# Latent attention, windowed pooling and gates with seven-product block projections

A Trainium2 kernel in Tile, and a series of changes to it. Each change is traced through the code, then its result is given.

Every instruction is first recorded as an `Op` in a `Plan`, which takes its dependencies from the overlap of the boxes that views read and write; `issue` then emits the ops in a scheduled order. Operands are split into a high and a low F32R part, and a product of two of them is three matmuls per chunk into PSUM. A `Pair` forms two output blocks by a seven-product scheme on 2×2 blocks: `ORDER` names the operands of each index, `run` accumulates them in the banks `a`, `b` and `c`, and the quarters `c11` to `c22` are combined from these banks. `step_on` loads items two ahead and calls the steps of the next pair's `preps` through `tick` between the products. SBUF tiles share slots by tag (45 "t", two "wh", two "wl"), and results such as `d_d`, `gp_d`, `gate_d` and `y_d` pass through DRAM.

## The inputs

The reference program's inputs, by name, type and shape:

~~~text
x: float32 [1, 1024, 1024]
norm_in: float32 [1024]
w_in: float32 [1024, 4256]
q_norm: float32 [384]
w_uq: float32 [384, 8, 96]
kv_norm: float32 [256]
w_ukv: float32 [256, 8, 128]
pool_w: float32 [4, 128, 128]
pool_scale: float32 [512]
w_branch_attn: float32 [512, 1024]
w_branch_pool: float32 [512, 1024]
w_out: float32 [1024, 1024]
norm_final: float32 [1024]
~~~

## The kernel

This version passes the check below. Parts that the changes do not touch are left out, as marked.

~~~python
from contextlib import ExitStack
import concourse.bass as bass
import concourse.tile as tile
from concourse import mybir
from concourse._compat import with_exitstack
from concourse.masks import make_identity
F32 = mybir.dt.float32
F32R = mybir.dt.float32r
AF = mybir.ActivationFunctionType
ALU = mybir.AluOpType
AX = mybir.AxisListType
P = 128
T = 1024
D = 1024
EPS = 1e-6
HEADS = 8
QK_DIM = 96
Q_RANK = 384
KV_RANK = 256
N_BG = 4
WARM = 8
SLOTS = {"t": 45, "wr": 1, "wh": 2, "wl": 2, "go": 2, "oa": 2, "s": 2, "p": 2, "o": 1, "f": 1}
PSUM = "spof"
class Buf:
    def __init__(self, make, tag):
        self.make, self.tag, self.real = make, tag, None
        self.writes, self.reads = [], []
        self.users = 0
        self.placed = None
    def get(self):
        if self.real is None:
            self.real = self.make()
        return self.real
class View:
    def __init__(self, buf, p0, p1, c0, c1, conv=()):
        self.buf, self.box, self.conv = buf, (p0, p1, c0, c1), conv
    def __getitem__(self, key):
        p0, p1, c0, c1 = self.box
        ps, cs = key
        a, b, _ = ps.indices(p1 - p0)
        c, d, _ = cs.indices(c1 - c0)
        return View(self.buf, p0 + a, p0 + b, c0 + c, c0 + d, self.conv)
    @property
    def n(self):
        return self.box[3] - self.box[2]
    def via(self, f):
        return View(self.buf, *self.box, self.conv + (f,))
    def f32(self):
        return self.via(lambda a: a.bitcast(F32))
    def ap(self):
        p0, p1, c0, c1 = self.box
        a = self.buf.get()[p0:p1, c0:c1]
        for f in self.conv:
            a = f(a)
        return a
def real(x):
    return x.ap() if isinstance(x, View) else x
class Op:
    __slots__ = ("eng", "emit", "cost", "need", "outs", "prio", "bufs", "end", "left", "start", "bytes")
def _hit(a, b):
    return a[0] < b[1] and b[0] < a[1] and a[2] < b[3] and b[2] < a[3]
class Plan:
    def __init__(self):
        self.ops = []
        self.bufs = {}
    def add(self, eng, emit, cost, reads, writes, nbytes=0):
        op = Op()
        op.eng, op.emit, op.cost, op.bytes = eng, emit, cost, nbytes
        op.prio = len(self.ops)
        need = {}
        op.bufs = []
        for v, w in [(v, False) for v in reads] + [(v, True) for v in writes]:
            if not isinstance(v, View):
                continue
            b = v.buf
            for box, o in b.writes:
                if o is not op and _hit(box, v.box):
                    need[id(o)] = o
            if w:
                for box, o in b.reads:
                    if o is not op and _hit(box, v.box):
                        need[id(o)] = o
            if b not in op.bufs:
                op.bufs.append(b)
                b.users += 1
            (b.writes if w else b.reads).append((v.box, op))
        op.need = list(need.values())
        op.outs = []
        op.end = None
        op.left = len(op.need)
        for o in op.need:
            o.outs.append(op)
        self.ops.append(op)
    LAT = {("PE", "PE"): 0, ("DMA", "PE"): 0.0}
    def order(self):
        free = {t: [0.0] * n for t, n in SLOTS.items()}
        turn = {t: [] for t in SLOTS}
        seen = set()
# ... lines 99 to 167 left out
    def issue(self):
        for op in self.order():
            op.emit()
# ... lines 171 to 192 left out
):
    nc = tc.nc
    ctx.enter_context(tc.manual_schedule())
    cp = ctx.enter_context(tc.tile_pool(name="cp", bufs=1))
    tp = ctx.enter_context(tc.tile_pool(name="tp", bufs=1))
    pp = ctx.enter_context(tc.tile_pool(name="pp", bufs=1, space=bass.MemoryType.PSUM))
    plan = Plan()
    uid = [0]
    def buf(tag, cols, dt, name):
        uid[0] += 1
        nm = f"{name}_{uid[0]}"
        pool = pp if tag in PSUM else tp
        b = Buf(lambda: pool.tile([P, cols], dt, tag=tag, bufs=SLOTS[tag], name=nm), tag)
        b.nm = name
        return View(b, 0, P, 0, cols)
    def const(cols, dt, name):
        b = Buf(lambda: cp.tile([P, cols], dt, name=name), None)
        return View(b, 0, P, 0, cols)
    def dram(rows, name):
        b = Buf(lambda: tc.dram_tile([rows, T], F32, name=name), None)
        return View(b, 0, rows, 0, T)
    def t32(name):
        return buf("t", T, F32, name)
    def tr(name):
        return buf("t", T, F32R, name)
    def psum(v):
        return isinstance(v, View) and v.buf.tag is not None and v.buf.tag in PSUM
    def views(*xs):
        return [x for x in xs if isinstance(x, View)]
    def mms(seq, onto=False):
        def emit():
            kw = {"skip_group_check": True} if onto else {}
            for o, a, b, s, e in seq:
                nc.tensor.matmul(real(o), real(a), real(b), start=s, stop=e, **kw)
        cost = sum(max(60.0, 13.0 + b.n / 2.4) for _, _, b, _, _ in seq)
        plan.add("PE", emit, cost, [x for m in seq for x in m[1:3]], [m[0] for m in seq])
    def transposes(seq):
        def emit():
            for o, a in seq:
                nc.tensor.transpose(real(o), real(a), real(ident))
        plan.add("PE", emit, 109.0 * len(seq), [m[1] for m in seq] + [ident], [m[0] for m in seq])
    def act(o, x, func, scale=1.0, bias=None, acc=None):
        def emit():
            kw = {} if bias is None else {"bias": real(bias)}
            if acc is not None:
                kw["accum_out"] = real(acc)
            nc.scalar.activation(real(o), real(x), func, scale=real(scale), **kw)
        c = 0.8333 * x.n + (52 if psum(x) else 94)
        c += 93 * len(views(scale, bias, acc))
        plan.add("ACT", emit, c, views(x, scale, bias), views(o, acc))
    def acopy(o, x):
        plan.add(
            "ACT",
            lambda: nc.scalar.copy(real(o), real(x)),
            0.8333 * x.n + (52 if psum(x) else 94),
            [x],
            [o],
        )
    def tt(o, a, b, op, eng="DVE"):
        e = nc.vector if eng == "DVE" else nc.gpsimd
        c = 1.2 * a.n + 70 if eng == "DVE" else 2.7 * a.n + 150
        plan.add(eng, lambda: e.tensor_tensor(real(o), real(a), real(b), op), c, [a, b], [o])
    def ts(o, a, s1, s2, op0, op1=None, eng="DVE"):
        e = nc.vector if eng == "DVE" else nc.gpsimd
        if eng == "POOL":
            c = 1.0 * a.n + 90
        elif psum(a):
# ... lines 260 to 262 left out
        def emit():
            if op1 is None:
                e.tensor_scalar(real(o), real(a), real(s1), None, op0)
            else:
                e.tensor_scalar(real(o), real(a), real(s1), real(s2), op0, op1)
        plan.add(eng, emit, c, views(a, s1, s2), [o])
    def stt(o, a, s, b, op0, op1):
        c = 1.0417 * a.n + 68 + 62 * len(views(s))
        plan.add(
            "DVE",
            lambda: nc.vector.scalar_tensor_tensor(real(o), real(a), real(s), real(b), op0, op1),
            c,
            views(a, s, b),
            [o],
        )
    def recip(o, a):
        plan.add("DVE", lambda: nc.vector.reciprocal(real(o), real(a)), 8.333 * a.n + 67, [a], [o])
    def vcopy(o, a, eng="DVE"):
        e = nc.vector if eng == "DVE" else nc.gpsimd
        plan.add(eng, lambda: e.tensor_copy(real(o), real(a)), 0.521 * a.n + 68, [a], [o])
    def negmax(o, a):
        plan.add(
            "DVE",
            lambda: nc.vector.tensor_reduce(real(o), real(a), axis=AX.X, op=ALU.max, negate=True),
            1.0417 * a.n + 66,
            [a],
            [o],
        )
    def shuffle(o, a):
        swap = [(i + 16) % 32 for i in range(32)]
        plan.add(
            "DVE", lambda: nc.vector.stream_shuffle(real(o), real(a), swap), 1.0417 * a.n + 68, [a], [o]
        )
    def memset(o, val):
        plan.add("POOL", lambda: nc.gpsimd.memset(real(o), val), 0.85 * o.n + 40, [], [o])
    def dma(o, x):
        v = o if isinstance(o, View) else x
        p0, p1, c0, c1 = v.box
        plan.add(
            "SP",
            lambda: nc.sync.dma_start(real(o), real(x)),
            450,
            views(x),
            views(o),
            (p1 - p0) * (c1 - c0) * 4,
        )
    def split(h, l, x, eng="DVE"):
        acopy(h, x)
        tt(l, x, h.f32(), ALU.subtract, eng)
    def split_tile(x):
        h, l = tr("hi"), tr("lo")
        split(h, l, x)
        return h, l
    class Acc:
        def __init__(self, kind):
            if kind == "s":
                t = buf("s", T, F32, "ps")
                self.halves = [t[:, :512], t[:, 512:]]
                self.spans = [(t, 0, T)]
            else:
                self.halves = [buf(c, 512, F32, "pb") for c in kind]
                self.spans = [(t, 512 * i, 512 * i + 512) for i, t in enumerate(self.halves)]
    KINDS = ["s", "s", "pp", "of"]
    kind_at = [0]
    def next_acc():
        k = KINDS[kind_at[0] % 4]
        kind_at[0] += 1
        return Acc(k)
    def halves(hl):
        return [tuple((v[:, :512], v[:, 512:]) for v in pair) for pair in hl]
    def prod(acc, wh, wl, mov):
        n = len(mov)
        for k, (xh, xl) in enumerate(mov):
            seq = []
            for a, b, f, l in ((wh, xh, k == 0, False), (wh, xl, False, False), (wl, xh, False, k == n - 1)):
                for h in range(2):
                    seq.append((acc.halves[h], a[k], b[h], f, l))
            mms(seq)
# ... lines 341 to 343 left out
    warm = const(1, F32, "warm")
    act(warm, ones, AF.Square)
    vec = const(17, F32, "vec")
    dma(vec, vecs)
    gin = [vec[:, k : k + 1] for k in range(8)]
    gq = [vec[:, 8 + k : 9 + k] for k in range(3)]
    gkv = [vec[:, 11 + k : 12 + k] for k in range(2)]
    pscale = [vec[:, 13 + k : 14 + k] for k in range(4)]
    plan.add("POOL", lambda: make_identity(nc, real(ident)), 500, [], [ident])
    icount = const(16, F32, "icount")
    eps = const(1, F32, "eps")
    memset(eps, EPS)
    zero = buf("wl", 1024, F32R, "zero")[:, :512]
    plan.add("DVE", lambda: nc.vector.memset(real(zero.f32()), 0.0), 300, [], [zero])
    small = const(256, F32, "small")
    small_at = [0]
    def cell(n=1):
        a = small_at[0]
        small_at[0] += n
        return small[:, a : a + n]
    ring = {}
    def cell_of(tag, n, i):
        if (tag, i % n) not in ring:
            ring[tag, i % n] = cell()
        return ring[tag, i % n]
    kr_d = [dram(32, f"kr_d{i}") for i in range(2)]
    qr_d = [[dram(P, f"qr_d{t}{i}") for i in range(2)] for t in range(2)]
    qn_d = [[dram(P, f"qn_d{p}{i}") for i in range(2)] for p in range(4)]
    kn_d = [[dram(P, f"kn_d{p}{i}") for i in range(2)] for p in range(4)]
    gate_d = [dram(P, f"gate_d{t}") for t in range(16)]
    gp_d = [dram(P, f"gp_d{t}") for t in range(4)]
    d_d = [dram(P, f"d_d{t}") for t in range(4)]
    y_d = [dram(P, f"y_d{t}") for t in range(4)]
    ma_d = [dram(P, f"ma_d{t}") for t in range(8)]
    raw_tag = ["wr"]
    class Item:
        def __init__(self, src, width, kt, run):
            self.src, self.width, self.run, self.kt = src, width, run, kt
            self.tag = raw_tag[0]
        def load(self):
            if self.src is None:
                return
            self.raw = buf(self.tag, 1024, F32, "wr")
            n = self.kt * self.width
            o = self.raw[:, :n]
            if self.kt > 1:
                o = o.via(lambda a: a.rearrange("p (k c) -> p k c", k=self.kt))
            dma(o, self.src)
        def split(self):
            if self.src is None:
                return
            n = self.kt * self.width
            h = buf("wh", 1024, F32R, "wh")[:, :n]
            l = buf("wl", 1024, F32R, "wl")[:, :n]
            split(h, l, self.raw[:, :n])
            w = self.width
            self.h = [h[:, k * w : k * w + w] for k in range(self.kt)]
            self.l = [l[:, k * w : k * w + w] for k in range(self.kt)]
    class KrItem(Item):
        def split(self):
            t = buf("wh", 1024, F32R, "wh")[:, :512]
            k3 = lambda a: a.rearrange("p (k c) -> p k c", k=8)
            r = self.raw[:, :256].via(k3)
            hi = t.via(lambda a: k3(a)[:, :, 0:32])
            lo = t.via(lambda a: k3(a)[:, :, 32:64])
            acopy(hi, r)
            plan.ops[-1].cost = 310
            tt(lo, r, hi.f32(), ALU.subtract)
            plan.ops[-1].cost = 335
            self.h = [t[:, 64 * k : 64 * k + 64] for k in range(8)]
    items = []
    at = [0]
    def add(src, width, kt, run):
        items.append(Item(src, width, kt, run))
    def step(n=1):
        for _ in range(n):
            i = at[0]
            at[0] += 1
            if i + 1 < len(items):
                items[i + 1].split()
            if i + 2 < len(items):
                items[i + 2].load()
            items[i].run(items[i])
    xs = []
    sums = {}
    def add_square(key, sq):
        if key in sums:
            tt(sums[key], sums[key], sq, ALU.add, "POOL")
        else:
            sums[key] = sq
    pre = buf("f", 512, F32, "pre")
    for _ in range(WARM):
        mms([(pre, zero[:, :P], zero, True, True)])
        plan.ops[-1].cost = 427
    zq_acc = [Acc("s"), Acc("s"), Acc("pp")]
    def start_loads(k):
        w = t32("wq")
        x = t32("x")
        for a in range(0, T, 512 if k == 0 else T):
            b = a + (512 if k == 0 else T)
            dma(x[:, a:b], xT[k][:, a:b])
            if a == 0:
                dma(w[:, :Q_RANK], w_q[k])
        return w, x
    raws = [start_loads(k) for k in range(3)]
    for k in range(8):
        w, x = raws[k]
        wh, wl = buf("wh", 1024, F32R, "wqh"), buf("wl", 1024, F32R, "wql")
        xa, xb = tr("xa"), tr("xb")
        if k < 4:
            xs.append(((xa[:, :512], xb[:, :512]), (xa[:, 512:], xb[:, 512:])))
            step_n = 512
        else:
            xs.append(((xa[:, :512], xa[:, 512:]), (xb[:, :512], xb[:, 512:])))
            step_n = T
        for a in range(0, T, step_n):
            c = slice(a, a + step_n)
            h, l = (xs[k][0][a // 512], xs[k][1][a // 512]) if k < 4 else (xa, xb)
            act(h, x[:, c], AF.Copy, scale=gin[k])
            if a == 0:
                if k == 0:
                    vcopy(wh[:, :Q_RANK], w[:, :Q_RANK])
                    tt(wl[:, :Q_RANK], w[:, :Q_RANK], wh[:, :Q_RANK].f32(), ALU.subtract)
                else:
                    split(wh[:, :Q_RANK], wl[:, :Q_RANK], w[:, :Q_RANK])
            stt(l, x[:, c], gin[k], h.f32(), ALU.mult, ALU.subtract)
        if k + 3 < 8:
            raws.append(start_loads(k + 3))
        h, l = xs[k]
        for a, b, f, e in ((wh, h, k == 0, False), (wh, l, False, False), (wl, h, False, k == 7)):
            for hf in range(2):
                mms([(zq_acc[c].halves[hf], a[:, 128 * c : 128 * c + 128], b[hf], f, e) for c in range(3)])
    v_tok, r_tok = cell(8), cell(8)
    for i in range(8):
        xt = t32("xt")
        dma(xt, xr[128 * i : 128 * i + 128, :])
        act(xt, xt, AF.Square, acc=v_tok[:, i : i + 1])
    for j in range(16):
        memset(icount[:, j : j + 1], 1.0 / (j + 1))
    cos, sin = t32("cos"), t32("sin")
    state = {}
    def evac_latent(acc, g, key):
        z, sq = t32("z"), t32("zsq")
        for ps, a, b in acc.spans:
            act(sq[:, a:b], ps, AF.Square)
            ts(z[:, a:b], ps, g, None, ALU.mult)
        add_square(key, sq)
        return z
    def col_sum(key):
        acc = next_acc()
        sq = sums.pop(key)
        mms([(acc.halves[0][:, c : c + 1], sq[:, 128 * c : 128 * c + 128], ones, True, True) for c in range(8)])
        plan.ops[-1].cost = 16 * 107
        return acc.halves[0][:, 0:8]
    def inv_sqrt(o, x):
        act(o, x, AF.Sqrt)
        recip(o, o)
    def spread(t):
        acc = next_acc()
        transposes(
            [
                (
                    acc.halves[c // 4][:, 128 * (c % 4) : 128 * (c % 4) + 128],
                    t[:, c : c + 1].via(lambda a: a.to_broadcast([P, P])),
                )
                for c in range(8)
            ]
        )
        return acc
    f_tok = {"q": cell(8), "kv": cell(8)}
    zq, zkv = [], []
    def norm_tok(key, cs, ce):
        f = f_tok[key]
        a = col_sum(key)
        ts(f, v_tok, ce, None, ALU.mult)
        stt(f, a, cs, f, ALU.mult, ALU.add)
        inv_sqrt(f, f)
    def latent(z, facc):
        for ps, a, b in facc.spans:
            tt(z[:, a:b], z[:, a:b], ps, ALU.mult)
        return split_tile(z)
    def run_zkv(j):
        def run(it):
# ... lines 527 to 571 left out
    def scaled(acc):
        t = t32("g")
        for ps, a, b in acc.spans:
            tt(t[:, a:b], ps, state["r"][:, a:b], ALU.mult)
        return t
    def silu(t):
        s = t32("sig")
        act(s, t, AF.Sigmoid)
        tt(t, t, s, ALU.mult, "POOL")
        return t
    def run_gattn(j):
        def run(it):
            acc = next_acc()
            prod(acc, it.h, it.l, xs)
            if j == 0:
                f = spread(f_tok["kv"])
                state["ckv"] = [latent(z, f) for z in zkv]
            gates.append(silu(scaled(acc)))
        return run
    heads = []
    shared = {}
    def make_slots():
        heads.append({n: tr(n) for n in ("qh", "ql", "kh", "kl")})
    def dress_slots(d):
        mask = t32("mask")
        dma(mask[0:64, :], mask_t)
        dma(d["qh"][96:128, :].f32(), mask[0:32, :])
        dma(d["kh"][96:128, :].f32(), mask[32:64, :])
        memset(d["ql"][96:128, :].f32(), 0.0)
        memset(d["kl"][96:128, :].f32(), 0.0)
        dma(d["kh"][64:96, :].f32(), kr_d[0])
        dma(d["kl"][64:96, :].f32(), kr_d[1])
    def load_rope(h):
        d = heads[h % 2]
        j = 32 * (h % 4)
        for x, n in enumerate("hl"):
            dma(d["q" + n][64:96, :].f32(), qr_d[h // 4][x][j : j + 32, :])
    def load_head(h):
        d = heads[h % 2]
        p, r = h // 2, 64 * (h % 2)
        load_rope(h)
        for x, n in enumerate("hl"):
            dma(d["q" + n][0:64, :].f32(), qn_d[p][x][r : r + 64, :])
            dma(d["k" + n][0:64, :].f32(), kn_d[p][x][r : r + 64, :])
    def run_up(p, which, first):
        def run(it):
            acc = next_acc()
# ... lines 619 to 678 left out
    for j in range(2):
        add(w_z[j], 128, 8, run_zkv(j))
    items.append(KrItem(w_kr, 32, 8, run_kr))
    for j in range(2):
        add(w_z[2 + j], 128, 8, run_gattn(j))
# ... lines 684 to 693 left out
    for j in range(2, 4):
        add(w_z[2 + j], 128, 8, run_gattn(j))
    n_pre = len(items)
    def run_gate(t):
        def run(it):
            for h in range(2):
                c = slice(512 * h, 512 * h + 512)
                ps = buf("f", 512, F32, "pf")
                for k, (xh, xl) in enumerate(xs):
                    mms(
                        [
                            (ps, it.h[k], xh[h], k == 0, False),
                            (ps, it.h[k], xl[h], False, False),
                            (ps, it.l[k], xh[h], False, k == 7),
                        ]
                    )
                g = buf("go", 512, F32, "go")
                tt(g, ps, state["r"][:, c], ALU.mult)
                dma(gate_d[t][:, c], g)
        return run
    for t in range(N_BG):
        add(w_z[14 + t], 128, 8, run_gate(t))
    ys = []
    yp = [None] * 4
    merged = [None] * 8
    wo = [None] * 8
    gl = {}
    B = {
        "b11": [(xs[k][0][0], xs[k][1][0]) for k in range(4)],
        "b21": [(xs[4 + k][0][0], xs[4 + k][1][0]) for k in range(4)],
        "b22": [(xs[4 + k][0][1], xs[4 + k][1][1]) for k in range(4)],
    }
    lft, rgt = slice(0, 512), slice(512, T)
    x_again = {}
    def load_x(k):
        a, b = t32("xa"), t32("xb")
        dma(a, xT[k])
        dma(b, xT[4 + k])
        x_again[k] = (a, b)
    def put(name, v):
        t = tr(name)
        h, l = t[:, :512], t[:, 512:]
        split(h, l, v)
        B.setdefault(name, []).append((h, l))
    def block_sums(k):
        a, b = x_again.pop(k)
        tt(a[:, lft], a[:, rgt], a[:, lft], ALU.subtract)
        ts(a[:, lft], a[:, lft], gin[k], None, ALU.mult)
        act(a[:, rgt], a[:, rgt], AF.Copy, scale=gin[k])
        put("t1", a[:, lft])
        stt(a[:, rgt], b[:, rgt], gin[4 + k], a[:, rgt], ALU.mult, ALU.subtract)
        stt(b[:, rgt], b[:, rgt], gin[4 + k], a[:, lft], ALU.mult, ALU.subtract)
        put("t2", b[:, rgt])
        put("t3", a[:, rgt])
        stt(b[:, lft], b[:, lft], gin[4 + k], b[:, rgt], ALU.mult, ALU.subtract)
        put("t4", b[:, lft])
    class Pair(Item):
        ORDER = (("A11", "b11"), ("S2", "t2"), ("S1", "t1"), ("S3", "t3"), ("A12", "b21"), ("A22", "t4"), ("S4", "b22"))
        def __init__(self, i, posts, eng, beside=()):
            self.i, self.posts, self.eng, self.beside = i, posts, eng, dict(beside)
            self.src = w_z[i]
        def load(self):
            self.q = {}
            for e in range(2):
                raw = t32("wr")
                dma(raw.via(lambda a: a.rearrange("p (k c) -> p k c", k=8)), w_z[self.i + e])
                self.q[f"A{e + 1}1"], self.q[f"A{e + 1}2"] = raw[:, lft], raw[:, rgt]
        def operand(self, name):
            j = len(self.ops)
            t = buf(("wh", "t", "wl", "t", "wh", "t", "wl")[j], T, F32R, "wp")
            split(t[:, lft], t[:, rgt], self.q[name])
            self.ops[name] = [(t[:, 128 * k : 128 * k + 128], t[:, 512 + 128 * k : 640 + 128 * k]) for k in range(4)]
        def both(self, name, a, b, op, home):
            o = self.q[home]
            tt(o, self.q[a], self.q[b], op)
            self.q[name] = o
        def preps(self):
            self.ops = {}
            S, A = ALU.subtract, ALU.add
            return [
                lambda: (self.operand("A11"), self.operand("A22")),
                lambda: (self.both("S1", "A21", "A22", A, "A22"), self.both("S3", "A11", "A21", S, "A21")),
                lambda: (self.both("S2", "S1", "A11", S, "A11"), self.operand("S2")),
                lambda: self.operand("S1"),
                lambda: self.operand("S3"),
                lambda: self.operand("A12"),
                lambda: (self.both("S4", "A12", "S2", S, "A12"), self.operand("S4")),
            ]
        def product(self, bank, which, first):
            if which + 2 in self.beside:
                self.beside[which + 2].load()
            if which + 1 in self.beside:
                self.beside[which + 1].split()
            if which in self.beside:
                self.beside[which].go(self)
            a, b = self.ORDER[which]
            for k, ((ah, al), (bh, bl)) in enumerate(zip(self.ops[a], B[b])):
                mms(
                    [
                        (bank, ah, bh, first and k == 0, False),
                        (bank, ah, bl, False, False),
                        (bank, al, bh, False, k == 3),
                    ],
                    onto=not first,
                )
        def run(self, it, tick):
            s = buf("s", T, F32, "ps")
            a, c = s[:, lft], s[:, rgt]
            r = state["r"]
            o1, o2 = t32("z"), t32("z")
            c11, c12, c21, c22 = o1[:, lft], o1[:, rgt], o2[:, lft], o2[:, rgt]
            self.product(a, 0, True)
            acopy(c21, a)
            tick()
            b = buf("p", 512, F32, "pb")
            self.product(b, 1, True)
            tt(c12, b, c21, ALU.add)
            tick()
            self.product(c, 2, True)
            tt(c22, c, c21, ALU.add)
            tick()
            self.product(b, 3, False)
            tt(c22, b, c22, ALU.add)
            tt(c22, c22, r[:, rgt], ALU.mult, self.eng)
            tick()
            self.product(a, 4, False)
            tt(c11, a, r[:, lft], ALU.mult)
            tick()
            self.product(b, 5, False)
            tt(c21, b, c21, ALU.add)
            tt(c21, c21, r[:, lft], ALU.mult, self.eng)
            self.posts[1](o2)
            tick()
            self.product(c, 6, False)
            tt(c12, c, c12, ALU.add)
            tt(c12, c12, r[:, rgt], ALU.mult, self.eng)
            self.posts[0](o1)
            tick()
    loaded, ready = [0], [0]
    def step_on(n):
        for _ in range(n):
            i = at[0]
            at[0] += 1
            it = items[i]
            pair = isinstance(it, Pair)
            while loaded[0] < min(i + 3, len(items)):
                items[loaded[0]].load()
                loaded[0] += 1
            todo = []
            while ready[0] < min(i + 2, len(items)):
                nxt = items[ready[0]]
                ready[0] += 1
                todo += nxt.preps() if isinstance(nxt, Pair) else [nxt.split]
            tick = lambda: todo and todo.pop(0)()
            if pair:
                it.run(it, tick)
                while todo:
                    tick()
            else:
                while todo:
                    tick()
                it.run(it)
    def run_direct(t):
        def run(it):
            acc = next_acc()
            prod(acc, it.h, it.l, xs)
            gl[t] = scaled(acc)
            act(gl[t], gl[t], AF.Sigmoid)
        return run
    def run_branch_a(t):
        def run(it):
            if t < N_BG:
                gl[t] = t32("gate")
                dma(gl[t], gate_d[t])
                act(gl[t], gl[t], AF.Sigmoid)
            acc = next_acc()
            prod(acc, it.h, it.l, halves(ys))
            g = gl.pop(t)
# ... lines 872 to 878 left out
        return run
    def spill_silu(dst):
        def f(o):
            dma(dst, silu(o))
        return f
    def spill_sigmoid(dst):
        def f(o):
            act(o, o, AF.Sigmoid)
            dma(dst, o)
        return f
    def windows(g):
        def f(u):
            w = 2 << g
            cur = u
            sh = 1
            while sh < w:
                nxt = t32("win")
                tt(nxt[:, sh:], cur[:, sh:], cur[:, : T - sh], ALU.add, "POOL")
                vcopy(nxt[:, :sh], cur[:, :sh], "POOL")
                cur = nxt
                sh *= 2
            tt(cur[:, : w - 1], cur[:, : w - 1], icount[:, : w - 1], ALU.mult)
            tt(cur[:, : w - 1], cur[:, : w - 1], u[:, : w - 1], ALU.subtract)
            stt(cur[:, w - 1 :], cur[:, w - 1 :], 1.0 / w, u[:, w - 1 :], ALU.mult, ALU.subtract)
            dma(d_d[g], cur)
        return f
    class PoolItem(Item):
        def __init__(self, g):
            super().__init__(w_p if g == 0 else None, 128, 4, self.go)
            self.g = g
        def load(self):
            super().load()
            self.d, self.y = t32("d"), t32("gp")
            dma(self.d, d_d[self.g])
            dma(self.y, gp_d[self.g])
        def split(self):
            super().split()
            if self.g == 0:
                shared["pw"] = (self.h, self.l)
            self.ds = split_tile(self.d)
        def go(self, it):
            g = self.g
            acc = Acc("of")
            ph, pl = (v[g] for v in shared["pw"])
            prod(acc, [ph], [pl], halves([self.ds]))
            for ps, a, b in acc.spans:
                stt(self.y[:, a:b], ps, pscale[g], self.y[:, a:b], ALU.mult, ALU.mult)
            dma(y_d[g], self.y)
    class BranchItem(Item):
        def __init__(self, t):
            super().__init__(w_bp[t], 128, 4, self.go)
            self.t = t
        def load(self):
            super().load()
            self.g, self.m = t32("gate"), t32("ma")
            dma(self.g, gate_d[8 + self.t])
            dma(self.m, ma_d[self.t])
        def split(self):
            super().split()
            if self.t == 0:
                for g in range(4):
                    y = t32("y")
                    dma(y, y_d[g])
                    yp[g] = split_tile(y)
        def go(self, it):
            t, g = self.t, self.g
            raw = t32("wo")
            dma(raw, w_o[t])
            acc = next_acc()
            prod(acc, it.h, it.l, halves(yp))
            wo[t] = split_tile(raw)
            for ps, a, b in acc.spans:
                tt(g[:, a:b], ps, g[:, a:b], ALU.mult)
            tt(g, g, self.m, ALU.add, "DVE" if t == 7 else "POOL")
            merged[t] = split_tile(g)
    direct = list(range(N_BG, 8))
    for t in direct[:2]:
        add(w_z[14 + t], 128, 8, run_direct(t))
    raw_tag[0] = "t"
    for t in range(8):
        add(w_ba[t], 128, 4, run_branch_a(t))
        if t % 2 == 1 and len(direct) > 2 + t // 2:
            u = direct[2 + t // 2]
            add(w_z[14 + u], 128, 8, run_direct(u))
    for g in (0, 2):
        items.append(Pair(10 + g, (spill_silu(gp_d[g]), spill_silu(gp_d[g + 1])), "DVE"))
        items.append(Pair(6 + g, (windows(g), windows(g + 1)), "DVE"))
    pool = [PoolItem(g) for g in range(4)]
    for t, beside in ((8, ()), (10, [(2, pool[0]), (4, pool[1])]), (12, [(2, pool[2]), (4, pool[3])]), (14, ())):
        items.append(Pair(14 + t, (spill_sigmoid(gate_d[t]), spill_sigmoid(gate_d[t + 1])), "POOL", beside))
    for t in range(8):
        items.append(BranchItem(t))
    items[0].load()
    dma(cos, cos_t)
    dma(sin, sin_t)
    items[0].split()
    items[1].load()
    step(n_pre)
    dress_slots(heads[0])
    load_rope(0)
    make_slots()
    dress_slots(heads[1])
    big = [t32("pr") for _ in range(5)]
    pr_of = {7: (0, 0), 6: (1, 0), 0: (1, 896), 5: (2, 0), 1: (2, 768), 4: (3, 0), 2: (3, 640), 3: (4, 0)}
    count = [0]
    for h in range(HEADS):
# ... lines 985 to 987 left out
        for qr in range(4):
            prs = []
            for i in (2 * qr, 2 * qr + 1):
                nk = 128 * (i + 1)
                ps = buf("s", T, F32, "sc")
                q = slice(128 * i, 128 * i + 128)
                n = nk if nk <= 512 else nk // 2
                ps = ps[:, 512 - n :]
                for c in range(0, nk, n):
                    e = c + n
                    mms(
                        [
                            (ps[:, c:e], s["qh"][:, q], s["kh"][:, c:e], True, False),
                            (ps[:, c:e], s["qh"][:, q], s["kl"][:, c:e], False, False),
                            (ps[:, c:e], s["ql"][:, q], s["kh"][:, c:e], False, True),
                        ]
                    )
# ... lines 1005 to 1010 left out
                recip(ri, rs)
                ts(pr, pr, ri, 1.0, ALU.mult, ALU.mult, "POOL")
                prs.append(pr)
            o = buf("o", 512, F32, "o")
            for g in range(qr + 1):
                ps = buf("p", 512, F32, "pt")
                seq, parts = [], []
                n = 0
# ... lines 1019 to 1026 left out
                pt = tr("pT")
                split(pt[:, :n], pt[:, 512 : 512 + n], ps[:, :n])
                mms(
                    [
# ... lines 1031 to 1040 left out
                )
            a = buf("oa", 256, F32, "oa")
            r, c = (0, 64) if h % 2 == 0 else (64, 0)
            acopy(a[r : r + 64, :], o[c : c + 64, :256])
# ... lines 1045 to 1107 left out
def kernel(**inputs):
# ... lines 1109 to 1114 left out
    def chunks(w, kt):
        n = w.shape[1] // 128
        return w.reshape(kt, 128, n, 128).transpose(2, 1, 0, 3)
# ... lines 1118 to 1151 left out
    args = {
        k: nc.dram_tensor(k, a.shape, mybir.dt.from_np(a.dtype), kind="ExternalInput").ap()
        for k, a in arrays.items()
    }
    args["out"] = nc.dram_tensor("out", (T, D), F32, kind="ExternalOutput").ap()
# ... lines 1157 to 1161 left out
~~~

## The check

Each version is built for the chip and then run in the instruction-level simulator with its race detector on. The run must end, and the outputs must be finite and agree with the reference within bounds. A version can fail by a data race (a PSUM bank conflict among them), a semaphore race, a deadlock, NaN or inf, wrong values, a read of memory that it has not written, or a refusal by the build. The simulator fills memory that was never written with NaN and refuses most reads of bytes that still belong to an earlier tile. Tile gives a tile its slot at its first write; tiles of one tag take their slots in the order in which the code first writes them, while other ready work may be reordered; a deadlock over slots is found when the kernel is built.

## Change 1, to the kernel above

~~~diff
--- before.py
+++ after.py
@@ -748,7 +748,7 @@
         stt(b[:, lft], b[:, lft], gin[4 + k], b[:, rgt], ALU.mult, ALU.subtract)
         put("t4", b[:, lft])
     class Pair(Item):
-        ORDER = (("A11", "b11"), ("S2", "t2"), ("S1", "t1"), ("S3", "t3"), ("A12", "b21"), ("A22", "t4"), ("S4", "b22"))
+        ORDER = (("A11", "b11"), ("S1", "t1"), ("S2", "t2"), ("A12", "b21"), ("S3", "t3"), ("S4", "b22"), ("A22", "t4"))
         def __init__(self, i, posts, eng, beside=()):
             self.i, self.posts, self.eng, self.beside = i, posts, eng, dict(beside)
             self.src = w_z[i]
~~~

The change permutes the entries of `Pair.ORDER` and leaves `Pair.run` and `preps` as they were. Two things are to be checked: whether each index that `run` passes to `product` selects the operands whose result the bank `a`, `b` or `c` must hold at that point, and whether the "wh" and "wl" slots come free in the order in which `preps` writes the next operands.

`product` picks its operands by `self.ORDER[which]`, and `run` still sends index 1 to `b`, 2 to `c`, 3 to `b`, 4 to `a`, 5 to `b` and 6 to `c`. Bank `b` therefore collects S1·t1, A12·b21 and S4·b22, bank `a` A11·b11 and S3·t3, bank `c` S2·t2 and A22·t4. The quarter `c11` must be A11·b11+A12·b21, but `tt(c11, a, r[:, lft], ALU.mult)` stores A11·b11+S3·t3. `c22` takes `b` after index 3, with A12·b21 where S3·t3 belongs; `c12` receives A22·t4 in place of S4·b22, and `c21` lacks S2·t2.

The ticks write the next A11 and S3 in "wh" after indices 0 and 4, and the next S2 and S4 in "wl" after 2 and 6. The current pair reads these at 0, 4, 2 and 5, so each slot is released in time. `shared["pw"]` waits for index 4, which needs nothing from it. No wait closes, and the posts pass on four wrong quarters.

Verdict: it gives wrong values.

Result: the version gave wrong values.

~~~text
output 0 (1, 1024, 1024): relative error 1.373e+00 (under 2e-2 is asked for); farthest at (0, 272, 63): -11.345492362976074 for 9.120889663696289
~~~

## Change 2, to the kernel above

~~~diff
--- before.py
+++ after.py
@@ -277,9 +277,8 @@
         )
     def recip(o, a):
         plan.add("DVE", lambda: nc.vector.reciprocal(real(o), real(a)), 8.333 * a.n + 67, [a], [o])
-    def vcopy(o, a, eng="DVE"):
-        e = nc.vector if eng == "DVE" else nc.gpsimd
-        plan.add(eng, lambda: e.tensor_copy(real(o), real(a)), 0.521 * a.n + 68, [a], [o])
+    def vcopy(o, a):
+        plan.add("DVE", lambda: nc.vector.tensor_copy(real(o), real(a)), 0.521 * a.n + 68, [a], [o])
     def negmax(o, a):
         plan.add(
             "DVE",
@@ -748,7 +747,7 @@
         stt(b[:, lft], b[:, lft], gin[4 + k], b[:, rgt], ALU.mult, ALU.subtract)
         put("t4", b[:, lft])
     class Pair(Item):
-        ORDER = (("A11", "b11"), ("S2", "t2"), ("S1", "t1"), ("S3", "t3"), ("A12", "b21"), ("A22", "t4"), ("S4", "b22"))
+        ORDER = (("A11", "b11"), ("S1", "t1"), ("S2", "t2"), ("A12", "b21"), ("S3", "t3"), ("S4", "b22"), ("A22", "t4"))
         def __init__(self, i, posts, eng, beside=()):
             self.i, self.posts, self.eng, self.beside = i, posts, eng, dict(beside)
             self.src = w_z[i]
@@ -805,29 +804,29 @@
             self.product(a, 0, True)
             acopy(c21, a)
             tick()
+            self.product(c, 1, True)
+            tt(c22, c, c21, ALU.add)
+            tick()
             b = buf("p", 512, F32, "pb")
-            self.product(b, 1, True)
+            self.product(b, 2, True)
             tt(c12, b, c21, ALU.add)
             tick()
-            self.product(c, 2, True)
-            tt(c22, c, c21, ALU.add)
+            self.product(a, 3, False)
+            tt(c11, a, r[:, lft], ALU.mult)
             tick()
-            self.product(b, 3, False)
+            self.product(b, 4, False)
             tt(c22, b, c22, ALU.add)
             tt(c22, c22, r[:, rgt], ALU.mult, self.eng)
             tick()
-            self.product(a, 4, False)
-            tt(c11, a, r[:, lft], ALU.mult)
+            self.product(c, 5, False)
+            tt(c12, c, c12, ALU.add)
+            tt(c12, c12, r[:, rgt], ALU.mult, self.eng)
+            self.posts[0](o1)
             tick()
-            self.product(b, 5, False)
+            self.product(b, 6, False)
             tt(c21, b, c21, ALU.add)
             tt(c21, c21, r[:, lft], ALU.mult, self.eng)
             self.posts[1](o2)
-            tick()
-            self.product(c, 6, False)
-            tt(c12, c, c12, ALU.add)
-            tt(c12, c12, r[:, rgt], ALU.mult, self.eng)
-            self.posts[0](o1)
             tick()
     loaded, ready = [0], [0]
     def step_on(n):
@@ -894,7 +893,7 @@
             while sh < w:
                 nxt = t32("win")
                 tt(nxt[:, sh:], cur[:, sh:], cur[:, : T - sh], ALU.add, "POOL")
-                vcopy(nxt[:, :sh], cur[:, :sh], "POOL")
+                vcopy(nxt[:, :sh], cur[:, :sh])
                 cur = nxt
                 sh *= 2
             tt(cur[:, : w - 1], cur[:, : w - 1], icount[:, : w - 1], ALU.mult)
~~~

The change permutes `Pair.ORDER`, rearranges the products, evacuations and posts in `Pair.run`, and moves the copies in `windows` to the Vector engine. Two things are to be checked: whether each of `c11`, `c12`, `c21` and `c22` is still formed from the partial sums its bank holds when read, and whether the operand tiles, still prepared in the old order, obtain "wh", "wl" and "t" slots without a circular wait.

Bank `a` takes A11·b11 at index 0, copied to `c21`, and A12·b21 at 3, so `c11` reads their sum. Bank `c` takes S1·t1 and S4·b22 at 1 and 5; bank `b` takes S2·t2, S3·t3 and A22·t4 at 2, 4 and 6. On top of A11·b11, `c22` gains S1·t1, S2·t2, S3·t3; `c12` gains S2·t2, S1·t1, S4·b22; `c21` gains S2·t2, S3·t3, A22·t4. Each is scaled once, before its tile's post.

Ticks write the next A11 and S3 ("wh") after indices 0 and 4, S2 and S4 ("wl") after 2 and 6; the current ones are read at 0, 4, 2 and 5. The "wh" tile of `shared["pw"]` waits for index 4, which needs only S3, t3, the index-2 product in `b` and its read into `c12`, so it can precede the pool product; its "wl" tile waits for index 2, which needs no pool tile either. The next S3 and S4 then wait for the next pair's indices 0 and 2, which do not read them, and the next S2 for the current index 5. Index 4 asks for no new "t" tile, and `o1`, which `c12` needs, gets its slot without a pool product: at most 45 are then live, 28 in `B`, `r`, three operands, the next A22, four raw tiles, `o1`, `o2` and six of the pool. In `windows`, `nxt[:, :sh]` and `nxt[:, sh:]` are disjoint.

Verdict: it passes the check.

Result: the version passed the check.

## Change 3, on top of change 2

~~~diff
--- before.py
+++ after.py
@@ -277,8 +277,9 @@
         )
     def recip(o, a):
         plan.add("DVE", lambda: nc.vector.reciprocal(real(o), real(a)), 8.333 * a.n + 67, [a], [o])
-    def vcopy(o, a):
-        plan.add("DVE", lambda: nc.vector.tensor_copy(real(o), real(a)), 0.521 * a.n + 68, [a], [o])
+    def vcopy(o, a, eng="DVE"):
+        e = nc.vector if eng == "DVE" else nc.gpsimd
+        plan.add(eng, lambda: e.tensor_copy(real(o), real(a)), 0.521 * a.n + 68, [a], [o])
     def negmax(o, a):
         plan.add(
             "DVE",
@@ -771,11 +772,11 @@
             S, A = ALU.subtract, ALU.add
             return [
                 lambda: (self.operand("A11"), self.operand("A22")),
-                lambda: (self.both("S1", "A21", "A22", A, "A22"), self.both("S3", "A11", "A21", S, "A21")),
+                lambda: (self.both("S1", "A21", "A22", A, "A22"), self.operand("S1")),
+                lambda: self.both("S3", "A11", "A21", S, "A21"),
                 lambda: (self.both("S2", "S1", "A11", S, "A11"), self.operand("S2")),
-                lambda: self.operand("S1"),
+                lambda: self.operand("A12"),
                 lambda: self.operand("S3"),
-                lambda: self.operand("A12"),
                 lambda: (self.both("S4", "A12", "S2", S, "A12"), self.operand("S4")),
             ]
         def product(self, bank, which, first):
~~~

The change reorders the steps in `Pair.preps` so that operands are prepared nearer their order of use, and restores the engine argument of `vcopy`. Two things are to be checked: whether every `both` and `operand` call reads its quarter in `self.q` before another call overwrites that home, and whether the tags now given by position let "wh" and "wl" slots come free while `shared["pw"]` is held.

`operand("A11")` and `operand("A22")` read their quarters in the first step. S1 = A21+A22 then overwrites the home A22, and `operand("S1")` reads it at once. S3 = A11−A21 overwrites A21 after S1 has read it. S2 = S1−A11 overwrites A11 after S3 and the A11 operand have read it. `operand("A12")` precedes S4 = A12−S2, which overwrites A12, and `operand("S3")` reads a home that nothing changes later. Each call sees its intended matrix.

By position, "wh" now holds A11 and A12, "wl" S1 and S4. Ticks write the next ones after indices 0, 4, 1 and 6; the current ones are read at 0, 3, 1 and 5. With the pool weights, their "wh" tile waits for A12 at index 3 and their "wl" tile for S1 at index 1; neither product needs the pool. The next A12 waits for the next pair's index 0, the next S1 for the current index 5, the next S4 for the next pair's index 1. Each such product comes before the waiting tile's own use.

Verdict: it passes the check.

Result: the version passed the check.

## Change 4, to the kernel above

~~~diff
--- before.py
+++ after.py
@@ -824,11 +824,6 @@
             tt(c21, c21, r[:, lft], ALU.mult, self.eng)
             self.posts[1](o2)
             tick()
-            self.product(c, 6, False)
-            tt(c12, c, c12, ALU.add)
-            tt(c12, c12, r[:, rgt], ALU.mult, self.eng)
-            self.posts[0](o1)
-            tick()
     loaded, ready = [0], [0]
     def step_on(n):
         for _ in range(n):
~~~

The change removes the last product of `Pair.run`, with its two updates of `c12`, the call of `posts[0]` and a tick. Two things are to be checked: whether everything later read from `gp_d`, `d_d` and `gate_d` is still written and complete, and whether the remaining preparation steps run and the "wl" slot of the `S4` operand is released.

`posts[0](o1)` was the only call of a pair's first post. For `Pair(6 + g, ...)` that post is `windows(g)`, whose last line `dma(d_d[g], cur)` writes `d_d[0]` and `d_d[2]`; for the other pairs it writes `gp_d[0]`, `gp_d[2]` and the even `gate_d` from 8 to 14. `PoolItem.load` for g = 0 still executes `dma(self.d, d_d[self.g])`. `Plan.add` finds no write of that buffer, so nothing orders the load, and all 128 × 1024 values come from memory never written, which holds NaN. The `gp_d[0]` load stands one line later and the `gate_d` loads in `BranchItem.load`, so `d_d[0]` is met first.

Six ticks remain for seven steps, and `while todo:` in `step_on` calls the last one. The S4 tile is written by `split` and no product reads it; its release waits only for its accessors, so the "wl" slot comes back. What ends the computation is `d_d[0]`, loaded without ever having been stored.

Verdict: it produces NaN or inf.

Result: the version produced NaN or inf.

~~~text
NonfiniteError: d_d0_4583 has 131072 nan elements, 100%
~~~

## Change 5, on top of change 2

~~~diff
--- before.py
+++ after.py
@@ -19,7 +19,7 @@
 KV_RANK = 256
 N_BG = 4
 WARM = 8
-SLOTS = {"t": 45, "wr": 1, "wh": 2, "wl": 2, "go": 2, "oa": 2, "s": 2, "p": 2, "o": 1, "f": 1}
+SLOTS = {"t": 45, "w": 5, "go": 2, "oa": 2, "s": 2, "p": 2, "o": 1, "f": 1}
 PSUM = "spof"
 class Buf:
     def __init__(self, make, tag):
@@ -352,7 +352,7 @@
     icount = const(16, F32, "icount")
     eps = const(1, F32, "eps")
     memset(eps, EPS)
-    zero = buf("wl", 1024, F32R, "zero")[:, :512]
+    zero = buf("w", 1024, F32R, "zero")[:, :512]
     plan.add("DVE", lambda: nc.vector.memset(real(zero.f32()), 0.0), 300, [], [zero])
     small = const(256, F32, "small")
     small_at = [0]
@@ -374,7 +374,7 @@
     d_d = [dram(P, f"d_d{t}") for t in range(4)]
     y_d = [dram(P, f"y_d{t}") for t in range(4)]
     ma_d = [dram(P, f"ma_d{t}") for t in range(8)]
-    raw_tag = ["wr"]
+    raw_tag = ["w"]
     class Item:
         def __init__(self, src, width, kt, run):
             self.src, self.width, self.run, self.kt = src, width, run, kt
@@ -392,15 +392,15 @@
             if self.src is None:
                 return
             n = self.kt * self.width
-            h = buf("wh", 1024, F32R, "wh")[:, :n]
-            l = buf("wl", 1024, F32R, "wl")[:, :n]
+            h = buf("w", 1024, F32R, "wh")[:, :n]
+            l = buf("w", 1024, F32R, "wl")[:, :n]
             split(h, l, self.raw[:, :n])
             w = self.width
             self.h = [h[:, k * w : k * w + w] for k in range(self.kt)]
             self.l = [l[:, k * w : k * w + w] for k in range(self.kt)]
     class KrItem(Item):
         def split(self):
-            t = buf("wh", 1024, F32R, "wh")[:, :512]
+            t = buf("w", 1024, F32R, "wh")[:, :512]
             k3 = lambda a: a.rearrange("p (k c) -> p k c", k=8)
             r = self.raw[:, :256].via(k3)
             hi = t.via(lambda a: k3(a)[:, :, 0:32])
@@ -447,7 +447,7 @@
     raws = [start_loads(k) for k in range(3)]
     for k in range(8):
         w, x = raws[k]
-        wh, wl = buf("wh", 1024, F32R, "wqh"), buf("wl", 1024, F32R, "wql")
+        wh, wl = buf("w", 1024, F32R, "wqh"), buf("w", 1024, F32R, "wql")
         xa, xb = tr("xa"), tr("xb")
         if k < 4:
             xs.append(((xa[:, :512], xb[:, :512]), (xa[:, 512:], xb[:, 512:])))
@@ -748,8 +748,8 @@
         put("t4", b[:, lft])
     class Pair(Item):
         ORDER = (("A11", "b11"), ("S1", "t1"), ("S2", "t2"), ("A12", "b21"), ("S3", "t3"), ("S4", "b22"), ("A22", "t4"))
-        def __init__(self, i, posts, eng, beside=()):
-            self.i, self.posts, self.eng, self.beside = i, posts, eng, dict(beside)
+        def __init__(self, i, posts, eng):
+            self.i, self.posts, self.eng = i, posts, eng
             self.src = w_z[i]
         def load(self):
             self.q = {}
@@ -759,7 +759,7 @@
                 self.q[f"A{e + 1}1"], self.q[f"A{e + 1}2"] = raw[:, lft], raw[:, rgt]
         def operand(self, name):
             j = len(self.ops)
-            t = buf(("wh", "t", "wl", "t", "wh", "t", "wl")[j], T, F32R, "wp")
+            t = buf("tw"[j % 2], T, F32R, "wp")
             split(t[:, lft], t[:, rgt], self.q[name])
             self.ops[name] = [(t[:, 128 * k : 128 * k + 128], t[:, 512 + 128 * k : 640 + 128 * k]) for k in range(4)]
         def both(self, name, a, b, op, home):
@@ -771,20 +771,14 @@
             S, A = ALU.subtract, ALU.add
             return [
                 lambda: (self.operand("A11"), self.operand("A22")),
-                lambda: (self.both("S1", "A21", "A22", A, "A22"), self.both("S3", "A11", "A21", S, "A21")),
+                lambda: (self.both("S1", "A21", "A22", A, "A22"), self.operand("S1")),
+                lambda: self.both("S3", "A11", "A21", S, "A21"),
                 lambda: (self.both("S2", "S1", "A11", S, "A11"), self.operand("S2")),
-                lambda: self.operand("S1"),
+                lambda: self.operand("A12"),
                 lambda: self.operand("S3"),
-                lambda: self.operand("A12"),
                 lambda: (self.both("S4", "A12", "S2", S, "A12"), self.operand("S4")),
             ]
         def product(self, bank, which, first):
-            if which + 2 in self.beside:
-                self.beside[which + 2].load()
-            if which + 1 in self.beside:
-                self.beside[which + 1].split()
-            if which in self.beside:
-                self.beside[which].go(self)
             a, b = self.ORDER[which]
             for k, ((ah, al), (bh, bl)) in enumerate(zip(self.ops[a], B[b])):
                 mms(
@@ -917,7 +911,7 @@
             self.ds = split_tile(self.d)
         def go(self, it):
             g = self.g
-            acc = Acc("of")
+            acc = next_acc()
             ph, pl = (v[g] for v in shared["pw"])
             prod(acc, [ph], [pl], halves([self.ds]))
             for ps, a, b in acc.spans:
@@ -929,6 +923,10 @@
             self.t = t
         def load(self):
             super().load()
+            if self.t == 0:
+                for g in range(4):
+                    yp[g] = t32("y")
+                    dma(yp[g], y_d[g])
             self.g, self.m = t32("gate"), t32("ma")
             dma(self.g, gate_d[8 + self.t])
             dma(self.m, ma_d[self.t])
@@ -936,9 +934,7 @@
             super().split()
             if self.t == 0:
                 for g in range(4):
-                    y = t32("y")
-                    dma(y, y_d[g])
-                    yp[g] = split_tile(y)
+                    yp[g] = split_tile(yp[g])
         def go(self, it):
             t, g = self.t, self.g
             raw = t32("wo")
@@ -960,11 +956,14 @@
             u = direct[2 + t // 2]
             add(w_z[14 + u], 128, 8, run_direct(u))
     for g in (0, 2):
-        items.append(Pair(10 + g, (spill_silu(gp_d[g]), spill_silu(gp_d[g + 1])), "DVE"))
+        items.append(Pair(10 + g, (spill_silu(gp_d[g]), spill_silu(gp_d[g + 1])), "POOL"))
+    for g in (0, 2):
         items.append(Pair(6 + g, (windows(g), windows(g + 1)), "DVE"))
-    pool = [PoolItem(g) for g in range(4)]
-    for t, beside in ((8, ()), (10, [(2, pool[0]), (4, pool[1])]), (12, [(2, pool[2]), (4, pool[3])]), (14, ())):
-        items.append(Pair(14 + t, (spill_sigmoid(gate_d[t]), spill_sigmoid(gate_d[t + 1])), "POOL", beside))
+    for t in (8, 10, 12, 14):
+        items.append(Pair(14 + t, (spill_sigmoid(gate_d[t]), spill_sigmoid(gate_d[t + 1])), "POOL"))
+        if t in (10, 12):
+            for g in (t - 10, t - 9):
+                items.append(PoolItem(g))
     for t in range(8):
         items.append(BranchItem(t))
     items[0].load()
~~~

The change merges the weight tags into a five-slot "w", reassigns `Pair` operands and reorders their preparation, makes each `PoolItem` a separate item, and moves the `y_d` loads into `BranchItem.load`. Two things are to be checked: whether five "w" slots suffice for all tiles live together, `shared["pw"]` included, and whether each `y_d[g]` is written by `PoolItem.go` before `BranchItem.load` reads it.

A plain item holds two "w" tiles, its successor two more, and one raw tile makes five. A pair takes "w" at odd `j`: A22, S2 and S3. The next pair's S2 and S3 are written at ticks 4 and 6, after indices 2 and 4 have read the current ones, so two pairs peak at four. `shared["pw"]` adds two only while a single pair's three are live, again five. The slots suffice.

The list runs `PoolItem(2)`, `PoolItem(3)`, the pair for t = 14, `BranchItem(0)`. `step_on` loads up to `min(i + 3, len(items))` before `it.run(it)`, so in the step of `PoolItem(3)` it calls the load of `BranchItem(0)`, two places on. There `dma(yp[g], y_d[g])` is recorded for g = 0 to 3. The first three were stored in earlier steps, but `dma(y_d[g], self.y)` for g = 3 stands in `go`, later in this same step. `Plan.add` knows only recorded ops: the read of `y_d[3]` waits for no write, and the write waits for the read. The load takes memory never written, all NaN.

Verdict: it produces NaN or inf.

Result: the version produced NaN or inf.

~~~text
NonfiniteError: y_d3_5033 has 131072 nan elements, 100%
~~~

## Change 6, to the kernel above

~~~diff
--- before.py
+++ after.py
@@ -805,14 +805,17 @@
             self.product(a, 0, True)
             acopy(c21, a)
             tick()
+            self.product(c, 1, True)
+            tt(c22, c, c21, ALU.add)
+            tick()
             b = buf("p", 512, F32, "pb")
-            self.product(b, 1, True)
+            self.product(b, 2, True)
             tt(c12, b, c21, ALU.add)
             tick()
-            self.product(c, 2, True)
-            tt(c22, c, c21, ALU.add)
+            self.product(a, 3, False)
+            tt(c11, a, r[:, lft], ALU.mult)
             tick()
-            self.product(b, 3, False)
+            self.product(b, 4, False)
             tt(c22, b, c22, ALU.add)
             tt(c22, c22, r[:, rgt], ALU.mult, self.eng)
             tick()
~~~

The change rewrites the products with indices 1 to 4 in `Pair.run`, with their banks and evacuations, leaving `ORDER` and the later steps as they were. Two things are to be checked: whether each entry of `ORDER` enters exactly the banks its sums need, exactly as often as needed, and whether `c11` is finally written from a bank `a` holding only its own sum.

`ORDER` still reads A11·b11, S2·t2, S1·t1, S3·t3, A12·b21, A22·t4, S4·b22. The new lines put index 1 into `c`, 2 into `b`, 3 into `a` and 4 into `b`; the kept lines put 4 into `a`, 5 into `b`, 6 into `c`. Index 4 thus enters twice. `c22` sums A11·b11, S2·t2, S1·t1 and A12·b21, where S3·t3 is due instead of A12·b21. `c21` gains S1·t1 and A12·b21 where S2·t2 and S3·t3 are due. A second fault follows: `self.beside[which].go(self)` is called twice for 4, so two pool items multiply `self.y` twice, but the earlier pairs have stored wrong quarters before that.

`c11` is written after index 3 and again after the second index 4. `start` needs `first and k == 0`, so bank `a` is not cleared between them; the Trainium skill's page "PSUM — Partial Sum Buffer" says a matmul without the clearing flag adds where the bit is set. The final `c11` is A11·b11+S3·t3+A12·b21, scaled: one product too many.

Verdict: it gives wrong values.

Result: the version gave wrong values.

~~~text
output 0 (1, 1024, 1024): relative error 1.412e+00 (under 2e-2 is asked for); farthest at (0, 906, 846): -9.648216247558594 for 11.076128959655762
~~~

## Change 7, on top of change 2

~~~diff
--- before.py
+++ after.py
@@ -771,11 +771,11 @@
             S, A = ALU.subtract, ALU.add
             return [
                 lambda: (self.operand("A11"), self.operand("A22")),
-                lambda: (self.both("S1", "A21", "A22", A, "A22"), self.both("S3", "A11", "A21", S, "A21")),
+                lambda: (self.both("S1", "A21", "A22", A, "A22"), self.operand("S1")),
+                lambda: self.both("S3", "A11", "A21", S, "A21"),
                 lambda: (self.both("S2", "S1", "A11", S, "A11"), self.operand("S2")),
-                lambda: self.operand("S1"),
+                lambda: self.operand("A12"),
                 lambda: self.operand("S3"),
-                lambda: self.operand("A12"),
                 lambda: (self.both("S4", "A12", "S2", S, "A12"), self.operand("S4")),
             ]
         def product(self, bank, which, first):
@@ -827,6 +827,11 @@
             tt(c21, b, c21, ALU.add)
             tt(c21, c21, r[:, lft], ALU.mult, self.eng)
             self.posts[1](o2)
+            tick()
+            self.product(c, 6, False)
+            tt(c12, c, c12, ALU.add)
+            tt(c12, c12, r[:, rgt], ALU.mult, self.eng)
+            self.posts[0](o1)
             tick()
     loaded, ready = [0], [0]
     def step_on(n):
~~~

The change reorders the steps in `Pair.preps` and appends to `Pair.run` a product with index 6 into `c`, two updates of `c12`, a call of `posts[0]` and a tick. Two things are to be checked: whether the reordered operands read each quarter before its home is overwritten, and whether `c12` and what `posts[0]` stores from `o1` contain each product and scaling exactly once.

`operand("A22")` reads its quarter in the first step, before S1 overwrites that home in the second. S3 replaces A21 after S1 has read it; S2 replaces A11 after S3 and `operand("A11")` have read it; `operand("A12")` precedes S4, which replaces A12. Every operand tile holds its own matrix.

In the version it starts from, index 5 completes `c12` as A11·b11+S2·t2+S1·t1+S4·b22, scales it and calls `posts[0](o1)`; index 6, A22·t4, belongs to `b`. The appended `product(c, 6, False)` adds A22·t4 to a `c` that still holds S1·t1+S4·b22. The next `tt` adds all three to a finished `c12`, and the last one scales it again. So two products count twice and A22·t4 is foreign. `silu` and the sigmoid post work in place, so in those pairs the second post also applies its function again to `c11`. The second store covers the same rows, and `Plan.add` orders it behind the first, so later loads read the wrong values.

Verdict: it gives wrong values.

Result: the version gave wrong values.

~~~text
output 0 (1, 1024, 1024): relative error 9.410e-01 (under 2e-2 is asked for); farthest at (0, 880, 165): 10.240619659423828 for -7.047780513763428
~~~
